# A change to a kernel

A Trainium2 kernel in Tile for eight cores. Each change is traced through the code before it is run; then its result is given, and at the end why.

## The inputs

From the reference program:

~~~python
D_MODEL = 1024
BATCH = 1
SEQ = 512
DEPTH = 1
ATTN_HEADS = 8
ATTN_HEAD_DIM = 64
ATTN_WIDTH = ATTN_HEADS * ATTN_HEAD_DIM
GMLP_GROUPS = 8
GMLP_GROUP_DIM = 64
GMLP_WIDTH = GMLP_GROUPS * GMLP_GROUP_DIM
MIX_WIDTH = ATTN_WIDTH + GMLP_WIDTH
IN_COLS = 3 * ATTN_WIDTH + 2 * GMLP_WIDTH
Q_BLOCK = 128
GMLP_CHUNK = 128
PEER_HEADS = 8
PEER_N_KEYS = 128
PEER_N_EXPERTS = PEER_N_KEYS * PEER_N_KEYS
PEER_QUERY_DIM = 256
PEER_HALF = PEER_QUERY_DIM // 2
PEER_TOPK = 16
PEER_TOKEN_BLOCK = 128
PLE_DIM = 256
LN_EPS = 1e-5
DEEPNORM_ALPHA = (2.0 * DEPTH) ** 0.25
DEEPNORM_BETA = (8.0 * DEPTH) ** -0.25
kernel_name = "hybrid_sb_attn_gmlp_peer_deepnorm"
_drawn_inputs = setup_float32
def setup_float32(seed: int = 0) -> dict:
    key = jax.random.key(0)
    ks = jax.random.split(key, 24)
    f32 = jnp.float32
    n = lambda k, shape, s: jax.random.normal(k, shape, f32) * s
    L = DEPTH
    return {
        "x": n(ks[0], (BATCH, SEQ, D_MODEL), 1.0),
        "p": n(ks[1], (DEPTH, BATCH, SEQ, PLE_DIM), 1.0),
        "w_in": n(ks[2], (L, D_MODEL, IN_COLS), D_MODEL ** -0.5),
        "attn_out_g": 1.0 + n(ks[3], (L, ATTN_WIDTH), 0.05),
        "gmlp_vn_g": 1.0 + n(ks[4], (L, GMLP_WIDTH), 0.05),
        "gmlp_vn_b": n(ks[5], (L, GMLP_WIDTH), 0.02),
        "gmlp_ws": n(ks[6], (L, GMLP_GROUPS, GMLP_CHUNK, GMLP_CHUNK), GMLP_CHUNK ** -0.5),
        "gmlp_bs": 1.0 + n(ks[7], (L, GMLP_GROUPS, GMLP_CHUNK), 0.1),
        "gmlp_out_g": 1.0 + n(ks[8], (L, GMLP_WIDTH), 0.05),
        "w_out": n(ks[9], (L, MIX_WIDTH, D_MODEL), MIX_WIDTH ** -0.5 * DEEPNORM_BETA),
        "ln1_g": 1.0 + n(ks[10], (L, D_MODEL), 0.05),
        "ln1_b": n(ks[11], (L, D_MODEL), 0.02),
        "peer_wq": n(ks[12], (L, D_MODEL, PEER_HEADS * PEER_QUERY_DIM), D_MODEL ** -0.5),
        "peer_subkeys": n(ks[13], (L, PEER_HEADS, 2, PEER_N_KEYS, PEER_HALF), PEER_HALF ** -0.5),
        "peer_u": n(ks[14], (L, PEER_N_EXPERTS, D_MODEL), D_MODEL ** -0.5),
        "peer_v": n(ks[15], (L, PEER_N_EXPERTS, D_MODEL), DEEPNORM_BETA),
        "ln2_g": 1.0 + n(ks[16], (L, D_MODEL), 0.05),
        "ln2_b": n(ks[17], (L, D_MODEL), 0.02),
        "ple_wproj": n(ks[18], (L, PLE_DIM, D_MODEL), PLE_DIM ** -0.5 * DEEPNORM_BETA),
        "ple_wgate": n(ks[19], (L, D_MODEL, D_MODEL), D_MODEL ** -0.5),
        "ple_bgate": n(ks[20], (L, D_MODEL), 0.02),
        "ln3_g": 1.0 + n(ks[21], (L, D_MODEL), 0.05),
        "ln3_b": n(ks[22], (L, D_MODEL), 0.02),
    }
def setup_float32(seed=0):
    import zlib
    import numpy as np
    out = dict(_drawn_inputs(seed))
    spreads = {}
    factors = {'gmlp_vn_b': 3.793, 'ln2_b': 2.969, 'ple_bgate': 29.207, 'ln3_b': 2.835}
    for name, (base, spread) in spreads.items():
        noise = np.random.default_rng([zlib.crc32(name.encode()), seed]).standard_normal(out[name].shape)
        drawn = base * np.exp(spread * noise) if base else spread * noise
        out[name] = __import__('jax').numpy.asarray(drawn.astype(out[name].dtype))
    for name, factor in factors.items():
        out[name] = (out[name] * factor).astype(out[name].dtype)
    return out
def setup_inputs():
    return {k: jnp.asarray(v).astype(jnp.bfloat16) for k, v in setup_float32(0).items()}
~~~

## The kernel

This version passes the check below.

~~~python
from concourse import mybir
import concourse.bass as bass
BF = mybir.dt.bfloat16
F32 = mybir.dt.float32
F16 = mybir.dt.float16
I32 = mybir.dt.int32
ALU = mybir.AluOpType
ACT = mybir.ActivationFunctionType
RG = [list(range(8))]
CORES = ("core_a", "core_b", "hbm")
ALPHA = 2.0 ** 0.25
EPS = 1e-5
def input_shard_spec():
    return {
        "p": (None, None, CORES, None),
        "gmlp_vn_g": (None, CORES),
        "gmlp_vn_b": (None, CORES),
        "gmlp_ws": (None, CORES, None, None),
        "gmlp_bs": (None, CORES, None),
        "peer_wq": (None, None, CORES),
        "peer_subkeys": (None, CORES, None, None, None),
        "peer_u": (None, CORES, None),
        "peer_v": (None, CORES, None),
    }
def kernel(tc, ins, outs):
    nc = tc.nc
    out = outs[0]
    pid = nc.sync.partition_id()
    with tc.tile_pool(name="sb", bufs=1) as sb, tc.psum_pool(name="ps", bufs=1) as ps:
        with tc.manual_schedule():
            _body(tc, nc, ins, out, pid, sb, ps)
def _body(tc, nc, ins, out, pid, sb, ps):
    def T(shape, dt, name, **kw):
        return sb.tile(shape, dt, name=name, **kw)
    def P(shape, dt, name, tag, bufs):
        return ps.tile(shape, dt, name=name, tag=tag, bufs=bufs)
    def Z(shape, name, dt=F32):
        return P(shape, dt, name, "z", 4)
    def M(shape, name, dt=F32):
        return P(shape, dt, name, "m", 2)
    def TP(shape, name, dt=BF):
        return P(shape, dt, name, "tp", 2)
    dma = nc.sync.dma_start
    def power(o, i, e, n=1):
        nc.gpsimd.tensor_tensor(out=o, in0=i, in1=expo[e][:, 0:n], op=ALU.pow)
    def variance(nm, v, pst):
        nc.vector.tensor_scalar(out=nm, in0=pst[:], scalar1=-1.0, scalar2=None, op0=ALU.mult)
        nc.vector.scalar_tensor_tensor(out=v, in0=pst[:, 0:1], scalar=nm[:, 0:1], in1=nm[:, 1:2], op0=ALU.mult, op1=ALU.subtract)
        nc.vector.tensor_scalar(out=v, in0=v, scalar1=EPS, scalar2=None, op0=ALU.add)
    from concourse.masks import make_identity
    idb = T([128, 128], BF, "idb")
    make_identity(nc, idb[:])
    warm = T([128, 512], BF, "warm", tag="e1")
    nc.vector.memset(warm[:], 0.0)
    nc.scalar.preload_act_table(ACT.Gelu)
    xf = T([128, 4, 1024], BF, "xf", tag="Fr")
    xs = ins["x"][0]
    win = T([128, 8, 8, 64], BF, "win", tag="or")
    w3 = ins["w_in"][0].rearrange("(k p) c -> p k c", p=128)
    def load_x(tt):
        dma(out=xf[:, tt, :], in_=xs[tt * 128:tt * 128 + 128, :])
    def load_win(slot, seg):
        dma(out=win[:, :, slot, :], in_=w3[:, :, bass.ds(pid * 64 + seg * 512, 64)])
    for t in range(4):
        load_x(t)
    load_win(0, 0)
    load_win(1, 1)
    load_win(3, 2)
    load_win(4, 4)
    load_win(2, 3)
    wor = T([128, 8, 1024], BF, "wor", tag="wor")
    wo2 = ins["w_out"][0].rearrange("(g s d) c -> g d s c", g=2, s=8)
    def load_wor(k):
        for g in range(2):
            dma(out=wor[g * 64:g * 64 + 64, k:k + 2, :], in_=wo2[g, :, k:k + 2, :])
    load_wor(0)
    load_wor(2)
    junk = T([8, 8], F16, "junk")
    junkf = T([8, 4], F32, "junkf")
    un = [T([128, 8, 1024], BF, f"un{i}") for i in range(2)]
    vw = [T([128, 8, 1024], BF, f"vw{i}") for i in range(2)]
    u3 = ins["peer_u"][0].rearrange("(a b) d -> b a d", b=128)
    v3 = ins["peer_v"][0].rearrange("(a b) d -> b a d", b=128)
    def load_u(lo, hi):
        for a in range(lo, hi):
            dma(out=un[a // 8][:, a % 8, :], in_=u3[:, a, :])
    wsn = T([128, 128], BF, "wsn")
    gb = T([32, 128], BF, "gb")
    gbo = T([8, 128], BF, "gbo")
    vng = T([128, 64], BF, "vng")
    vnb = T([128, 64], BF, "vnb")
    bsr = T([1, 128], BF, "bsr")
    x_nat = T([128, 512], BF, "x_nat", tag="x_nat")
    skn = T([128, 2, 128], BF, "skn", tag="skn")
    wqn = T([128, 8, 256], BF, "wqn", tag="oa1")
    def load_small():
        for dh in range(2):
            dma(out=x_nat[dh * 64:dh * 64 + 64, :], in_=xs[bass.ds(pid * 64, 64), dh * 512:dh * 512 + 512])
        dma(out=skn[:], in_=ins["peer_subkeys"][0, 0].rearrange("p n k -> n p k"))
        wq3 = ins["peer_wq"][0].rearrange("(k p) c -> p k c", p=128)
        for k in range(0, 8, 4):
            dma(out=wqn[:, k:k + 4, :], in_=wq3[:, k:k + 4, :])
    gdma = nc.gpsimd.dma_start
    rows = {}
    def load_rows(names):
        for nm, tag in names:
            r = T([128, 512], BF, "r_" + nm, tag=tag)
            for dh in range(2):
                dma(out=r[dh * 64:dh * 64 + 64, :], in_=ins[nm][0, dh * 512:dh * 512 + 512].partition_broadcast(64))
            rows[nm] = r
    def load_rows4(names):
        for nm, tag in names:
            r = T([128, 256], BF, "r_" + nm, tag=tag)
            for c in range(4):
                dma(out=r[c * 32:c * 32 + 32, :], in_=ins[nm][0, c * 256:c * 256 + 256].partition_broadcast(32))
            rows[nm] = r
    zneg = T([128, 128], BF, "zneg")
    nc.gpsimd.memset(zneg[:], 0.0)
    nc.gpsimd.affine_select(out=zneg[:], in_=zneg[:], compare_op=ALU.is_gt, fill=-30000.0, base=0, pattern=[[1, 128]], channel_multiplier=-1)
    ntri = T([128, 128], F16, "ntri")
    nc.gpsimd.memset(ntri[:], -1.0)
    nc.gpsimd.affine_select(out=ntri[:], in_=ntri[:], compare_op=ALU.is_ge, fill=0.0, base=0, pattern=[[-1, 128]], channel_multiplier=1)
    none_ = T([128, 128], F16, "none_")
    nc.gpsimd.memset(none_[:], -1.0)
    wmask = T([128, 128], BF, "wmask")
    nc.gpsimd.memset(wmask[:], 1.0)
    nc.gpsimd.affine_select(out=wmask[:], in_=wmask[:], compare_op=ALU.is_ge, fill=0.0, base=0, pattern=[[1, 128]], channel_multiplier=-1)
    onesel = T([128, 1], BF, "onesel")
    nc.gpsimd.memset(onesel[:], 1.0 / 512)
    ones1 = T([1, 64], BF, "ones1")
    nc.gpsimd.memset(ones1[:], 1.0)
    ones1h = T([1, 128], F16, "ones1h")
    nc.gpsimd.memset(ones1h[:], 1.0)
    expo = {-0.5: T([128, 4], F32, "expm")}
    nc.gpsimd.memset(expo[-0.5][:], -0.5)
    epst = T([128, 1], F32, "epst")
    nc.gpsimd.memset(epst[:], EPS)
    iotn = T([128, 128], I32, "iotn")
    nc.gpsimd.iota(iotn[:], [[1, 128]], base=0, channel_multiplier=0)
    gdma(out=gbo[:, 0:64], in_=ins["attn_out_g"][0].rearrange("(k p) -> k p", p=64))
    gdma(out=gbo[:, 64:128], in_=ins["gmlp_out_g"][0].rearrange("(k p) -> k p", p=64))
    gdma(out=wsn[:], in_=ins["gmlp_ws"][0, 0])
    gdma(out=bsr[:], in_=ins["gmlp_bs"][0])
    gdma(out=vng[:], in_=ins["gmlp_vn_g"][0].partition_broadcast(128))
    gdma(out=vnb[:], in_=ins["gmlp_vn_b"][0].partition_broadcast(128))
    for i, nm in enumerate(("ln1_g", "ln1_b", "ln2_g", "ln2_b")):
        gdma(out=gb[i * 8:i * 8 + 8, :], in_=ins[nm][0].rearrange("(k p) -> k p", p=128))
    iorep = T([128, 128, 16], F16, "iorep", tag="iorep")
    idh = T([128, 128], F16, "idh")
    nc.vector.tensor_copy(idh[:], idb[:])
    pairm = T([128, 128], F32, "pairm")
    for h in range(2):
        sl = slice(h * 64, h * 64 + 64)
        nc.vector.tensor_scalar(out=pairm[sl, :].rearrange("p (c t) -> p c t", c=2), in0=idb[sl, sl].unsqueeze(1).to_broadcast([64, 2, 64]), scalar1=1.0 / 1024, scalar2=None, op0=ALU.mult)
    redm = T([128, 2, 32], F16, "redm")
    selm = T([128, 2, 2, 128], F16, "selm")
    stall = T([128, 8, 8], F32, "stall")
    mixg = T([128, 8, 64], F16, "mixg")
    mixa = T([128, 8, 64], F16, "mixa")
    x1A = [T([128, 8, 4, 64], F16, f"x1A{i}") for i in range(2)]
    keyr = T([64, 8, 48], F16, "keyr")
    with tc.collective(replica_groups=RG, shared_outs=[t[:] for t in [stall, mixg, mixa] + x1A + [keyr]], sems=6) as cc:
        sems = list(cc.sems)
        def send(dst, src, **kw):
            s = sems.pop(0)
            inc = cc.remote_dma_broadcast_einops(dst, src, remote_sem=s, **kw)
            return lambda: cc.wait_inc(s, inc, acquire=[dst])
        pw = M([128, 512], "pw")
        def warm_up(n):
            for _ in range(n):
                nc.tensor.matmul(pw[:], warm[:, 0:128], warm[:], start=True, stop=True)
        def dummy(n):
            pd = TP([128, 512], "pd", F32)
            for _ in range(n):
                nc.tensor.matmul(pd[:], idb[:], wor[:, 0, 0:512], start=True, stop=True)
        warm_up(5)
        xT = T([128, 8, 512], BF, "xT", tag="gr01")
        for tt in range(4):
            px = Z([128, 8, 128], f"px{tt}", BF)
            for k in range(8):
                nc.tensor.transpose(px[:, k], xf[:, tt, k * 128:k * 128 + 128], idb[:])
            (nc.scalar.copy if tt == 1 else nc.vector.tensor_copy)(xT[:, :, tt * 128:tt * 128 + 128], px[:])
            warm_up((0, 0, 0, 4)[tt])
        psA = Z([128, 512], "psA")
        for k in range(8):
            nc.tensor.matmul(psA[:], win[:, k, 0:2, :], xT[:, k, :], start=k == 0, stop=k == 7)
        psV = M([128, 4, 128], "psV")
        for tt in range(4):
            for k in range(8):
                nc.tensor.matmul(psV[:, tt, :], xT[:, k, tt * 128:tt * 128 + 128], win[:, k, 3:5, :], start=k == 0, stop=k == 7)
        qT = T([128, 512], F16, "qT", tag="fs0")
        kT = T([128, 512], F16, "kT", tag="fs1")
        nc.vector.tensor_scalar(out=qT[0:64], in0=psA[0:64, :], scalar1=0.125, scalar2=None, op0=ALU.mult)
        for half in (1, 0):
            nc.vector.tensor_copy(kT[0:64, half * 256:half * 256 + 256], psA[64:128, half * 256:half * 256 + 256])
        gv = T([128, 4, 64], F16, "gv", tag="gv")
        nc.scalar.activation(gv[:], psV[:, :, 64:128], ACT.Gelu)
        nc.scalar.preload_act_table(ACT.Softplus)
        vh = T([128, 4, 64], F16, "vh", tag="vh")
        nc.vector.tensor_copy(vh[:], psV[:, :, 0:64])
        gu = T([128, 512], F16, "gu", tag="fs2")
        gst = T([128, 4, 2], F32, "gst")
        gsq = T([128, 4, 64], F32, "gsq", tag="e0")
        nc.vector.tensor_mul(gsq[:], gv[:], gv[:])
        nc.vector.tensor_reduce(out=gst[:, :, 0], in_=gv[:], axis=mybir.AxisListType.X, op=ALU.add)
        nc.vector.tensor_reduce(out=gst[:, :, 1], in_=gsq[:], axis=mybir.AxisListType.X, op=ALU.add)
        rstall = send(stall[:], gst[:].rearrange("p a b -> p (a b)"), repeat="R p f -> S p R f")
        load_small()
        dma(out=junkf[:], in_=gst[0:8, 0:2, 0:2].rearrange("p a b -> p (a b)"))
        load_wor(4)
        load_wor(6)
        load_u(0, 1)
        zt = [None] * 4
        sp = T([128, 4, 512], F16, "sp", tag="gr2")
        for j in (3, 2, 1, 0):
            w = 512 - 128 * j
            z = Z([128, w], f"z{j}")
            nc.tensor.matmul(z[:], kT[0:64, j * 128:j * 128 + 128], qT[0:64, j * 128:], start=True, stop=False, skip_group_check=True)
            nc.tensor.matmul(z[:, 0:128], idb[:], zneg[:], start=False, stop=True, skip_group_check=True)
            zt[j] = z
            nc.scalar.activation(sp[:, j, 0:w], z[:], ACT.Softplus)
        nc.scalar.preload_act_table(ACT.Exp)
        aT = T([128, 4, 512], F16, "aT", tag="gr3")
        psO = M([64, 512], "psO")
        nc.tensor.matmul(psO[:], warm[:, 0:64], warm[:], start=True, stop=False, skip_group_check=True)
        for i in (3, 2, 1, 0):
            w = 512 - 128 * i
            for j in range(3, i - 1, -1):
                wj = 512 - 128 * j
                off = (j - i) * 128
                nc.tensor.matmul(zt[i][:, off:off + wj], (ntri if i == j else none_)[:], sp[:, j, 0:wj], start=False, stop=j == i, skip_group_check=True)
            nc.scalar.activation(aT[:, i, 0:w], zt[i][:], ACT.Exp)
        pws = TP([128, 128], "pws")
        nc.tensor.transpose(pws[:], wsn[:], idb[:])
        pgo = TP([128, 8], "pgo")
        nc.tensor.transpose(pgo[:], gbo[:], idb[0:8, 0:8])
        psB = M([128, 512], "psB")
        for k in range(8):
            nc.tensor.matmul(psB[64:128, :], win[:, k, 2, :], xT[:, k, :], start=k == 0, stop=k == 7)
        rstall()
        gtot = T([128, 4, 2], F32, "gtot")
        nc.vector.tensor_reduce(out=gtot[:].rearrange("p a b -> p (a b)"), in_=stall[:].rearrange("p r f -> p f r"), axis=mybir.AxisListType.X, op=ALU.add)
        gmv = T([128, 4, 2], F32, "gmv")
        nc.vector.tensor_scalar(out=gmv[:], in0=gtot[:], scalar1=1.0 / 512, scalar2=None, op0=ALU.mult)
        gvar = T([128, 4], F32, "gvar")
        nc.vector.tensor_mul(gvar[:], gmv[:, :, 0], gmv[:, :, 0])
        nc.vector.scalar_tensor_tensor(out=gvar[:], in0=gmv[:, :, 1], scalar=EPS, in1=gvar[:], op0=ALU.add, op1=ALU.subtract)
        bsr2 = T([1, 2, 128], BF, "bsr2")
        for i in range(2):
            nc.vector.tensor_copy(bsr2[:, i, :], bsr[:])
        wT = T([128, 128], BF, "wT")
        nc.vector.tensor_mul(wT[:], pws[:], wmask[:])
        goT = T([128, 8], BF, "goT")
        nc.vector.tensor_copy(goT[:], pgo[:])
        grs = T([128, 4], F32, "grs")
        power(grs[:], gvar[:], -0.5, 4)
        vln = T([128, 4, 64], F16, "vln", tag="e0")
        for c in range(4):
            nc.vector.tensor_scalar(out=vln[:, c, :], in0=gv[:, c, :], scalar1=gmv[:, c, 0:1], scalar2=grs[:, c:c + 1], op0=ALU.subtract, op1=ALU.mult)
        for i in (3, 2, 1, 0):
            c0 = i * 128
            nc.tensor.matmul(psO[:, c0:], vh[:, i, :], aT[:, i, 0:512 - c0], start=False, stop=i == 0, skip_group_check=True)
        mixO = T([64, 512], F16, "mixO", tag="mixO")
        nc.scalar.preload_act_table(ACT.Gelu)
        nc.scalar.activation(gu[64:128, :], psB[64:128, :], ACT.Gelu)
        nc.vector.tensor_copy(mixO[:], psO[:])
        dma(out=junk[:], in_=mixO[0:8, 0:8])
        load_u(1, 2)
        rma = send(mixa[0:64], mixO[:], rearrange="R p (S t) -> S p R t")
        nc.vector.tensor_mul(vln[:], vln[:], vng[:].unsqueeze(1).to_broadcast([128, 4, 64]))
        vlh = T([128, 4, 64], F16, "vlh", tag="vlh")
        nc.vector.tensor_add(vlh[:], vln[:], vnb[:].unsqueeze(1).to_broadcast([128, 4, 64]))
        psk = TP([128, 2, 128], "psk")
        for pp in range(2):
            nc.tensor.transpose(psk[:, pp, :], skn[:, pp, :], idb[:])
        skT = T([128, 2, 128], BF, "skT", tag="skT")
        wqT = T([128, 2, 8, 128], BF, "wqT", tag="oa0")
        def key_proj(pp):
            pq = TP([128, 8, 128], "pq")
            for k in range(8):
                nc.tensor.transpose(pq[:, k, :], wqn[:, k, pp * 128:pp * 128 + 128], idb[:])
            nc.scalar.copy(wqT[:, pp], pq[:])
        key_proj(0)
        mixT = T([128, 512], F16, "mixT", tag="fs3")
        psG = [Z([128, 256], f"psG{i}") for i in range(2)]
        for i in range(2):
            nc.tensor.matmul(psG[i][64:128, :], ones1[:], bsr2[:].rearrange("p a b -> p (a b)"), start=True, stop=False, skip_group_check=True)
            for c in (2 * i, 2 * i + 1):
                nc.tensor.matmul(psG[i][64:128, (c % 2) * 128:(c % 2) * 128 + 128], vlh[:, c, :], wT[:], start=False, stop=c % 2 == 1, skip_group_check=True)
        def ft_mm(a):
            pu = Z([128, 8, 128], f"pu{a}", BF)
            for k in range(8):
                nc.tensor.transpose(pu[:, k, :], un[a // 8][:, a % 8, k * 128:k * 128 + 128], idb[:])
            return pu
        def ft_ev(a, pu, eng):
            (nc.vector.tensor_copy if eng == 0 else nc.scalar.copy)(un[a // 8][:, a % 8, :], pu[:].rearrange("p k b -> p (k b)"))
        def ft(a, eng):
            ft_ev(a, ft_mm(a), eng)
        rma()
        mix = (mixa, mixg)
        msq = T([128, 8, 64], BF, "msq", tag="e1")
        psP = [M([128, 512], f"psP{g}") for g in range(2)]
        mixs = T([128, 8, 64], F16, "mixs", tag="zz")
        rms = T([128, 2], F32, "rms")
        y1 = T([128, 512], F32, "y1", tag="yy")
        st1 = T([128, 2], F32, "st1")
        def gain(g):
            sl = slice(g * 64, g * 64 + 64)
            nc.vector.tensor_tensor(out=mixs[sl], in0=mix[g][sl], in1=goT[sl].unsqueeze(2).to_broadcast([64, 8, 64]), op=ALU.mult)
        def square(g):
            sl = slice(g * 64, g * 64 + 64)
            nc.vector.tensor_mul(msq[sl], mix[g][sl], mix[g][sl])
        def proj(g, s):
            sl = slice(g * 64, g * 64 + 64)
            for dh in range(2):
                nc.tensor.matmul(psP[g][dh * 64:dh * 64 + 64, :], mixs[sl, s, :], wor[sl, s, dh * 512:dh * 512 + 512], start=s == 0, stop=s == 7)
        def mean_sq(g):
            sl = slice(g * 64, g * 64 + 64)
            psS = TP([128, 1], f"psS{g}", F32)
            for s in range(8):
                for dh in range(2):
                    nc.tensor.matmul(psS[dh * 64:dh * 64 + 64, :], msq[sl, s, :], onesel[sl], start=s == 0, stop=s == 7)
            return psS
        def rms_of(g, psS):
            nc.vector.tensor_scalar(out=rms[:, g:g + 1], in0=psS[:], scalar1=EPS, scalar2=None, op0=ALU.add)
            power(rms[:, g:g + 1], rms[:, g:g + 1], -0.5)
        for i in range(2):
            nc.vector.tensor_mul(mixT[64:128, i * 256:i * 256 + 256], gu[64:128, i * 256:i * 256 + 256], psG[i][64:128, :])
        rmg = send(mixg[64:128], mixT[64:128, :], rearrange="R p (S t) -> S p R t")
        dma(out=junk[:], in_=mixT[64:72, 0:8])
        load_u(2, 12)
        gain(0)
        nc.vector.tensor_copy(skT[:], psk[:])
        ft(0, 1)
        key_proj(1)
        for s in range(3):
            proj(0, s)
        pu1 = ft_mm(1)
        ft_ev(1, pu1, 1)
        rmg()
        gain(1)
        square(0)
        square(1)
        ax = T([128, 512], F32, "ax", tag="tg")
        nc.vector.tensor_scalar(out=ax[:], in0=x_nat[:], scalar1=ALPHA, scalar2=None, op0=ALU.mult)
        for s in range(5):
            proj(0, s + 3)
            proj(1, s)
            if s == 1:
                rms_of(0, mean_sq(0))
            if s == 3:
                rms_of(1, mean_sq(1))
        nc.vector.scalar_tensor_tensor(out=ax[:], in0=psP[0][:], scalar=rms[:, 0:1], in1=ax[:], op0=ALU.mult, op1=ALU.add)
        for s in range(5, 8):
            proj(1, s)
        pgb = TP([128, 32], "pgb")
        nc.tensor.transpose(pgb[:], gb[:], idb[0:32, 0:32])
        nc.vector.scalar_tensor_tensor(out=y1[:], in0=psP[1][:], scalar=rms[:, 1:2], in1=ax[:], op0=ALU.mult, op1=ALU.add, accum_out=st1[:, 0:1])
        gbT = T([128, 32], F32, "gbT")
        nc.vector.tensor_copy(gbT[:], pgb[:])
        wp = T([128, 8, 256], F16, "wp", tag="ga", bufs=2)
        pwps = []
        for k2 in range(4):
            pwp = Z([128, 2, 256], "pwp")
            for kk in range(2):
                for pp in range(2):
                    nc.tensor.matmul(pwp[:, kk, pp * 128:pp * 128 + 128], wqT[:, pp, k2 * 2 + kk, :], skT[:, pp, :], start=True, stop=True)
            pwps.append(pwp)
        def wp_ev(k2, eng):
            (nc.vector.tensor_copy if eng == 0 else nc.scalar.copy)(wp[:, k2 * 2:k2 * 2 + 2, :], pwps[k2][:])
        wp_ev(0, 1)
        sq = T([128, 512], BF, "sq", tag="sq")
        nc.scalar.activation(sq[:], y1[:], ACT.Square, accum_out=st1[:, 1:2])
        wp_ev(1, 0)
        pus = {2: ft_mm(2)}
        pst = TP([128, 2], "pst1", F32)
        nc.tensor.matmul(pst[:], pairm[:], st1[:], start=True, stop=True)
        nm1 = T([128, 2], F32, "nm1")
        nvar1 = T([128, 1], F32, "nvar1")
        variance(nm1[:], nvar1[:], pst)
        rs1 = T([128, 1], F32, "rs1")
        power(rs1[:], nvar1[:], -0.5)
        wp_ev(2, 1)
        wp_ev(3, 0)
        ft_ev(2, pus[2], 1)
        for a in (3, 4, 5):
            pus[a] = ft_mm(a)
        ft_ev(3, pus[3], 1)
        z1 = T([128, 512], F16, "z1", tag="zz")
        for i in range(2):
            nc.vector.tensor_scalar(out=z1[:, i * 256:i * 256 + 256], in0=y1[:, i * 256:i * 256 + 256], scalar1=nm1[:, 0:1], scalar2=rs1[:], op0=ALU.add, op1=ALU.mult)
        ptx = [TP([128, 2, 2, 64], f"ptx{i}", F16) for i in range(2)]
        for c in range(4):
            nc.tensor.transpose(ptx[c // 2][:, c % 2], z1[:, c * 128:c * 128 + 128], idh[:])
        pus[6] = ft_mm(6)
        x1T = [T([128, 4, 64], F16, f"x1T{i}", tag=f"xxT{i}") for i in range(2)]
        rx = []
        for i in range(2):
            for c in range(2):
                for dh in range(2):
                    k = dh * 4 + i * 2 + c
                    g, b = gbT[:, k:k + 1], gbT[:, 8 + k:9 + k]
                    if i == 0:
                        nc.vector.tensor_scalar(out=x1T[i][:, 2 * dh + c, :], in0=ptx[i][:, c, dh], scalar1=g, scalar2=b, op0=ALU.mult, op1=ALU.add)
                    else:
                        nc.scalar.activation(x1T[i][:, 2 * dh + c, :], ptx[i][:, c, dh], ACT.Identity, bias=b, scale=g)
            rx.append(send(x1A[i][:], x1T[i][:], repeat="R p c t -> S p R c t"))
        def xk(k):
            return x1A[(k // 2) % 2], 2 * (k // 4) + k % 2
        KORD = (0, 1, 4, 5, 2, 3, 6, 7)
        ft_ev(4, pus[4], 0)
        ft_ev(5, pus[5], 1)
        ft_ev(6, pus[6], 0)
        for a in range(7, 12):
            ft(a, a % 2)
        rx[0]()
        rx[1]()
        nc.gpsimd.iota(iorep[:], [[1, 128], [0, 16]], base=0, channel_multiplier=0, allow_small_or_imprecise_dtypes=True)
        dma(out=junk[0:1], in_=x1A[1][0:1, 0, 0, 0:8])
        load_u(12, 16)
        load_rows((("ln1_g", "rg"), ("ln1_b", "rb")))
        x1n = T([128, 512], F32, "x1n", tag="yy2")
        nc.gpsimd.tensor_tensor(out=x1n[:], in0=z1[:], in1=rows["ln1_g"][:], op=ALU.mult)
        nc.gpsimd.tensor_tensor(out=x1n[:], in0=x1n[:], in1=rows["ln1_b"][:], op=ALU.add)
        for a in range(16):
            dma(out=vw[a // 8][:, a % 8, :], in_=v3[:, a, :])
        gh = T([128, 16, 8, 64], F16, "gh", tag="gh")
        def hstep(a):
            ph = Z([128, 512], "ph")
            for k in KORD:
                xa, sl = xk(k)
                nc.tensor.matmul(ph[:], un[a // 8][:, a % 8, k * 128:k * 128 + 128], xa[:, :, sl, :], start=k == 0, stop=k == 7)
            nc.scalar.activation(gh[:, a].rearrange("p r t -> p (r t)"), ph[:], ACT.Gelu)
        psc = [Z([128, 256], f"psc{i}") for i in range(4)]
        for tt in range(4):
            for k in KORD:
                xa, sl = xk(k)
                for u in range(2):
                    nc.tensor.matmul(psc[tt][u * 64:u * 64 + 64, :], xa[:, 2 * tt + u, sl, :], wp[:, k, :], start=k == 0, stop=k == 7)
        pk = T([128, 4, 2, 128], F32, "pk", tag="ob0")
        top = T([128, 4, 2, 16], F32, "top")
        pk2a = T([128, 4, 2, 128], F32, "pk2a", tag="ob1")
        for tt in range(4):
            nc.vector.scalar_tensor_tensor(
                out=pk[:, tt].bitcast(I32), in0=psc[tt][:].rearrange("p (b c) -> p b c", b=2).bitcast(I32),
                scalar=-128, in1=iotn[:].unsqueeze(1).to_broadcast([128, 2, 128]), op0=ALU.bitwise_and, op1=ALU.bitwise_or)
            for pp in range(2):
                nc.vector.max(out=top[:, tt, pp, 0:8], in_=pk[:, tt, pp])
            for pp in range(2):
                nc.vector.match_replace(out=pk2a[:, tt, pp], in_to_replace=top[:, tt, pp, 0:8], in_values=pk[:, tt, pp], imm_value=-3.0e38)
            for pp in range(2):
                nc.vector.max(out=top[:, tt, pp, 8:16], in_=pk2a[:, tt, pp])
        for a in range(0, 3):
            hstep(a)
        ti = top[:].bitcast(I32)
        ia = T([128, 4, 16], I32, "ia")
        ib = T([128, 4, 16], I32, "ib")
        nc.vector.tensor_scalar(out=ia[:], in0=ti[:, :, 0, :], scalar1=127, scalar2=7, op0=ALU.bitwise_and, op1=ALU.logical_shift_left)
        nc.vector.tensor_scalar(out=ib[:], in0=ti[:, :, 1, :], scalar1=127, scalar2=None, op0=ALU.bitwise_and)
        mx = T([128, 4], F32, "mx")
        nc.vector.tensor_add(mx[:], top[:, :, 0, 0], top[:, :, 1, 0])
        v1 = T([128, 4, 16], F32, "v1")
        nc.vector.tensor_sub(v1[:], top[:, :, 0, :], mx[:].unsqueeze(2).to_broadcast([128, 4, 16]))
        groups = ((0, 1, 16), (1, 1, 8), (2, 2, 5), (4, 4, 3), (8, 8, 1))
        NC_ = 54
        cand = T([128, 4, NC_], F32, "cand", tag="fs3")
        code = T([128, 4, NC_], I32, "code", tag="mixO")
        o = 0
        for i0, ni, nj in groups:
            for dst, s1, s2, op in ((cand, v1[:], top[:, :, 1, :], ALU.add), (code, ia[:], ib[:], ALU.bitwise_or)):
                nc.vector.tensor_tensor(
                    out=dst[:, :, o:o + ni * nj].rearrange("p h (i j) -> p h i j", i=ni),
                    in0=s1[:, :, i0:i0 + ni].unsqueeze(3).to_broadcast([128, 4, ni, nj]),
                    in1=s2[:, :, 0:nj].unsqueeze(2).to_broadcast([128, 4, ni, nj]), op=op)
            o += ni * nj
        gexp = T([128, 4, NC_], F32, "gexp", tag="x_nat")
        nc.scalar.activation(gexp[:], cand[:], ACT.Exp)
        nc.scalar.preload_act_table(ACT.Gelu)
        for a in range(3, 7):
            hstep(a)
            ft(9 + a, 1)
        th = T([128, 4, 16], F32, "th")
        def top16(dst, src, imm):
            tmp = T([128, 4, NC_], F32, "c2", tag="fs2")
            for p0 in (0, 2):
                for tt in (p0, p0 + 1):
                    nc.vector.max(out=dst[:, tt, 0:8], in_=src[:, tt])
                for tt in (p0, p0 + 1):
                    nc.vector.match_replace(out=tmp[:, tt], in_to_replace=dst[:, tt, 0:8], in_values=src[:, tt], imm_value=imm)
                for tt in (p0, p0 + 1):
                    nc.vector.max(out=dst[:, tt, 8:16], in_=tmp[:, tt])
        top16(th, cand, -3.0e38)
        msk = T([128, 4, NC_], F32, "msk", tag="e0")
        nc.vector.tensor_tensor(out=msk[:], in0=cand[:], in1=th[:, :, 15:16].to_broadcast([128, 4, NC_]), op=ALU.is_ge)
        nc.vector.tensor_mul(msk[:], msk[:], gexp[:])
        key = msk
        nc.vector.scalar_tensor_tensor(
            out=key[:].rearrange("p a b -> p (a b)").bitcast(I32), in0=msk[:].rearrange("p a b -> p (a b)").bitcast(I32), scalar=-16384,
            in1=code[:].rearrange("p a b -> p (a b)"), op0=ALU.bitwise_and, op1=ALU.bitwise_or)
        k16 = T([128, 4, 16], F32, "k16")
        top16(k16, key, -1.0)
        ki = k16[:].bitcast(I32)
        abi = T([128, 4, 2, 16], I32, "abi")
        nc.vector.tensor_scalar(out=abi[:, :, 0, :], in0=ki, scalar1=16383, scalar2=7, op0=ALU.bitwise_and, op1=ALU.logical_shift_right)
        nc.vector.tensor_scalar(out=abi[:, :, 1, :], in0=ki, scalar1=127, scalar2=None, op0=ALU.bitwise_and)
        graw = T([128, 4, 16], F32, "graw")
        nc.vector.tensor_scalar(out=graw[:].bitcast(I32), in0=ki, scalar1=-16384, scalar2=None, op0=ALU.bitwise_and)
        gz = T([128, 4], F32, "gz")
        nc.vector.tensor_reduce(out=gz[:], in_=graw[:], axis=mybir.AxisListType.X, op=ALU.add)
        nc.vector.reciprocal(gz[:], gz[:])
        keys = T([64, 4, 2, 3, 16], F16, "keys")
        for u in range(2):
            sl = slice(u * 64, u * 64 + 64)
            nc.vector.tensor_copy(keys[:, :, u, 0:2, :], abi[sl])
            nc.vector.tensor_mul(keys[:, :, u, 2, :], graw[sl], gz[sl].unsqueeze(2).to_broadcast([64, 4, 16]))
        rkey = send(keyr[:], keys[:].rearrange("p u w v k -> p (u w) (v k)"), rearrange="R q S f -> S q R f")
        rkey()
        dma(out=junk[0:1], in_=keyr[0:1, 0, 0:8])
        wgt = T([128, 8, 1024], BF, "wgt", tag="wor")
        wg3 = ins["ple_wgate"][0].rearrange("(k p) c -> p k c", p=128)
        for k in range(8):
            dma(out=wgt[:, k, :], in_=wg3[:, k, :])
        bgr = T([1, 128], BF, "bgr", tag="tg")
        dma(out=bgr[:], in_=ins["ple_bgate"][:, bass.ds(pid * 128, 128)])
        wgs = T([128, 8, 128], BF, "wgs", tag="fs0")
        dma(out=wgs[:], in_=wg3[:, :, bass.ds(pid * 128, 128)])
        pn = T([64, 256], BF, "pn")
        dma(out=pn[:], in_=ins["p"][0, 0])
        load_rows4((("ln2_g", "r1"), ("ln2_b", "r2"), ("ln3_g", "rg"), ("ln3_b", "rb")))
    Gr01 = T([128, 2, 8, 16, 16], F16, "Gr01", tag="gr01")
    Gr = [Gr01[:, 0], Gr01[:, 1]] + [T([128, 8, 16, 16], F16, f"Gr{i}", tag=f"gr{i}")[:] for i in (2, 3)]
    csb = [T([1, 8, 128], F16, f"csb{i}", tag=("yy", "csb1")[i]) for i in range(2)]
    Frt = T([128, 4, 1024], F16, "Frt", tag="Fr")
    Ort = T([128, 2, 8, 256], BF, "Ort", tag="or")
    with tc.collective(replica_groups=RG, shared_outs=[Gr01[:], Gr[2], Gr[3], Frt[:], Ort[:], csb[0][:], csb[1][:]], sems=21) as cc:
        sems = list(cc.sems)
        kv = T([64, 3, 8, 16], F16, "kv", tag="kv")
        nc.vector.tensor_copy(kv[:], keyr[:].rearrange("p r (v k) -> p v r k", v=3))
        pkt = TP([128, 3, 64], "pkt", F16)
        for v in range(3):
            nc.tensor.transpose(pkt[:, v, :], kv[:, v].rearrange("p r k -> p (r k)"), idh[0:64, 0:64])
        kT3 = T([128, 3, 64], F16, "kT3")
        nc.vector.tensor_copy(kT3[:], pkt[:])
        hstep(7)
        hstep(8)
        box = {}
        def cs1():
            gbp = T([128, 8, 2], F16, "gbp")
            for v in range(2):
                nc.vector.tensor_copy(gbp[:, :, v], gbT[:, 16 + 8 * v:24 + 8 * v])
            e2 = T([1, 2], BF, "e2")
            nc.vector.memset(e2[:, 0:1], 0.0)
            nc.vector.memset(e2[:, 1:2], 1.0)
            pcs = TP([128, 2], "pcs", F32)
            for k in range(8):
                nc.tensor.matmul(pcs[:], wgs[:, k, :], gbp[:, k, :], start=k == 0, stop=False)
            nc.tensor.matmul(pcs[:], bgr[:], e2[:], start=False, stop=True)
            csl = T([128, 2], F16, "csl")
            nc.scalar.copy(csl[:], pcs[:])
            box["csl"] = csl
        def cs2():
            csl = box["csl"]
            pct = TP([1, 2, 128], "pct", F16)
            for v in range(2):
                nc.tensor.transpose(pct[:, v], csl[:, v:v + 1], idh[:])
            csr = T([1, 2, 128], F16, "csr")
            nc.scalar.copy(csr[:], pct[:])
            rcs = [send2(cc, sems, csb[v][:], csr[:, v], repeat="R p f -> S p R f") for v in range(2)]
            box["rcs"] = rcs
        rG = []
        nc.gpsimd.memset(selm[:], 0.0)
        nc.gpsimd.memset(redm[:], 0.0)
        pair4 = T([128, 128], F32, "pair4", tag="pairm")
        def selm_fill():
            for u in range(2):
                nc.vector.tensor_reduce(out=redm[:, u, u * 16:u * 16 + 16], in_=idb[:].rearrange("p (r q) -> p q r", r=8), axis=mybir.AxisListType.X, op=ALU.max)
            for c in range(4):
                sl = slice(c * 32, c * 32 + 32)
                nc.vector.tensor_scalar(out=pair4[sl, :].rearrange("p (c t) -> p c t", c=4), in0=idb[sl, sl].unsqueeze(1).to_broadcast([32, 4, 32]), scalar1=1.0 / 1024, scalar2=None, op0=ALU.mult)
            for nm in ("ln2_g", "ln2_b"):
                nc.vector.tensor_scalar(out=rows[nm][:], in0=rows[nm][:], scalar1=ALPHA, scalar2=None, op0=ALU.mult)
            for h in range(2):
                for c2 in range(2):
                    nc.vector.tensor_copy(selm[:, h, c2, :].rearrange("p (d c t) -> p d c t", d=2, c=2)[:, :, c2, :], idb[:].rearrange("p (d h t) -> p d h t", d=2, h=2)[:, :, h, :])
        x1h = T([128, 512], F16, "x1h", tag="zz")
        wpj = T([128, 2, 1024], BF, "wpj", tag="iorep")
        def make_at(tt, cuts, at=None):
            if at is None:
                rG[tt]()
                at = T([128, 16, 8, 16], F16, "at", tag="ga", bufs=2)
            grv = Gr[tt].rearrange("p r a t -> p a r t")
            for lo, hi in zip(cuts[:-1], cuts[1:]):
                nc.vector.tensor_tensor(out=at[:, lo:hi], in0=gh[:, lo:hi, :, tt * 16:tt * 16 + 16], in1=grv[:, lo:hi], op=ALU.mult)
            return at
        for tt in range(4):
            oa = T([128, 128, 16], F16, "oa", tag=f"oa{tt % 2}")
            ob = T([128, 128, 16], F16, "ob", tag=f"ob{tt % 2}")
            def bc(v):
                return kT3[:, v, tt * 16:tt * 16 + 16].unsqueeze(1).to_broadcast([128, 128, 16])
            nc.vector.tensor_tensor(out=oa[:], in0=iorep[:], in1=bc(0), op=ALU.is_equal)
            nc.vector.tensor_tensor(out=ob[:], in0=iorep[:], in1=bc(1), op=ALU.is_equal)
            nc.vector.tensor_tensor(out=oa[:], in0=oa[:], in1=bc(2), op=ALU.mult)
            gs = T([128, 8, 16, 16], F16, "gs", tag="ga", bufs=2)
            for q in range(4):
                pg = (TP if q % 2 == 0 else M)([128, 4, 128], "pg", F32)
                for t in range(4):
                    nc.tensor.matmul(pg[:, t, :], ob[:, :, q * 4 + t], oa[:, :, q * 4 + t], start=True, stop=True)
                nc.scalar.copy(gs[:].rearrange("p s a t -> p (s a) t")[:, :, q * 4:q * 4 + 4], pg[:].rearrange("p t a -> p a t"))
            rG.append(send2(cc, sems, Gr[tt], gs[:], rearrange="R p S a t -> S p R a t"))
            if tt == 3:
                nc.scalar.mul(x1h[:], x1n[:], ALPHA)
                at0 = make_at(0, (0, 8, 12))
            for a in ((9, 10), (11, 12), (13, 14), (15,))[tt]:
                hstep(a)
                if a == 13:
                    cs1()
                if a == 14:
                    cs2()
        dma(out=wpj[:], in_=ins["ple_wproj"][0].rearrange("(k p) c -> p k c", p=128))
        make_at(0, (12, 15, 16), at0)
        rF = []
        def v_step(tt, at, hooks):
            last = tt == 3
            pf0 = Z([128, 512], "pf0")
            if last:
                pf1 = [Z([128, 256], f"pf1{i}") for i in range(2)]
            else:
                pf1 = [Z([128, 512], "pf1")]
            n1 = len(pf1)
            w1 = 512 // n1
            fs = T([128, 2, 512], F16, "fs", tag=f"fs{tt % 2}")
            def mm0(a):
                nc.tensor.matmul(pf0[:], at[:, a].rearrange("p r t -> p (r t)"), vw[a // 8][:, a % 8, 0:512], start=a == 0, stop=a == 15)
            def mm1(a):
                for i in range(n1):
                    nc.tensor.matmul(pf1[i][:], at[:, a].rearrange("p r t -> p (r t)"), vw[a // 8][:, a % 8, 512 + i * w1:512 + i * w1 + w1], start=a == 0, stop=a == 15)
            if last:
                for a in range(16):
                    mm0(a)
                    if a % 2 == 0 and a // 2 in hooks:
                        hooks[a // 2]()
                nc.scalar.copy(fs[:, 0], pf0[:])
                rF.append(send2(cc, sems, Frt[:, tt, 0:512], fs[:, 0], rearrange="R (S q) f -> S (R q) f"))
                for i in range(2):
                    for a in range(16):
                        nc.tensor.matmul(pf1[i][:], at[:, a].rearrange("p r t -> p (r t)"), vw[a // 8][:, a % 8, 512 + i * w1:512 + i * w1 + w1], start=a == 0, stop=a == 15)
                    nc.vector.tensor_copy(fs[:, 1, i * w1:i * w1 + w1], pf1[i][:])
                    rF.append(send2(cc, sems, Frt[:, tt, 512 + i * w1:512 + i * w1 + w1], fs[:, 1, i * w1:i * w1 + w1], rearrange="R (S q) f -> S (R q) f"))
            else:
                for a in range(16):
                    mm0(a)
                    mm1(a)
                    if a in hooks:
                        hooks[a]()
                nc.vector.tensor_copy(fs[:, 0], pf0[:])
                nc.scalar.copy(fs[:, 1], pf1[0][:])
                rF.append(send2(cc, sems, Frt[:, tt], fs[:].rearrange("p d f -> p (d f)"), rearrange="R (S q) f -> S (R q) f"))
        def wproj1():
            ppT = TP([128, 2, 64], "ppT")
            for k in range(2):
                nc.tensor.transpose(ppT[:, k, :], pn[:, k * 128:k * 128 + 128], idb[0:64, 0:64])
            pT = T([128, 2, 64], BF, "pT")
            nc.vector.tensor_copy(pT[:], ppT[:])
            return pT
        def gate_rows():
            for w in box["rcs"]:
                w()
            box["cm"] = T([128, 1024], F16, "cm", tag="oa0")
            for i in range(2):
                pcm = M([128, 512], "pcm")
                nc.tensor.matmul(pcm[:], ones1h[:], csb[0][:].rearrange("p r f -> p (r f)")[:, i * 512:i * 512 + 512], start=True, stop=True)
                nc.scalar.mul(box["cm"][:, i * 512:i * 512 + 512], pcm[:], 1.0 / 1024)
        def gate_bias():
            pgb_ = M([128, 256], "pgbias")
            for c in range(4):
                nc.tensor.matmul(pgb_[c * 32:c * 32 + 32, :], ones1h[:, 0:32], csb[1][:].rearrange("p r f -> p (r f)")[:, c * 256:c * 256 + 256], start=True, stop=True, tile_position=(0, c * 32))
            box["gbias"] = T([128, 256], F32, "gbias", tag="tg")
            nc.scalar.copy(box["gbias"][:], pgb_[:])
        pph = T([128, 2, 256], F16, "pph", tag="sq")
        def wproj2(pT, h):
            pps = M([128, 256], "pps")
            for k in range(2):
                for c in range(4):
                    nc.tensor.matmul(pps[c * 32:c * 32 + 32, :], pT[:, k, h * 32:h * 32 + 32], wpj[:, k, c * 256:c * 256 + 256], start=k == 0, stop=k == 1, tile_position=(0, c * 32))
            nc.scalar.mul(pph[:, h], pps[:], 0.5)
        class Tail:
            pass
        def t0(h):
            o = Tail()
            o.pr = M([128, 256], "pr")
            for c2 in range(2):
                nc.tensor.matmul(o.pr[:], selm[:, h, c2, :], x1h[:, c2 * 256:c2 * 256 + 256], start=c2 == 0, stop=False, skip_group_check=True)
            rF[2 * h]()
            add_f(o, h, 0, range(4), False)
            return o
        def add_f(o, h, u, cs, stop):
            for c in cs:
                nc.tensor.matmul(o.pr[c * 32:c * 32 + 32, :], redm[:, u, :], Frt[:, 2 * h + u, c * 256:c * 256 + 256], start=False, stop=stop, tile_position=(0, c * 32), skip_group_check=True)
        def t1(h, o):
            rF[2 * h + 1]()
            if h == 0:
                add_f(o, h, 1, range(4), True)
            else:
                add_f(o, h, 1, range(2), True)
                rF[4]()
                add_f(o, h, 1, range(2, 3), True)
                wproj2(box["p"], 1)
                keep_warm(1)
                rF[5]()
                add_f(o, h, 1, range(3, 4), True)
            o.st = T([128, 2], F32, f"stt{h}")
            o.y = T([128, 256], F16, f"y2{h}", tag=("mixO", "kv")[h])
            nc.vector.tensor_scalar(out=o.y[:], in0=o.pr[:], scalar1=1.0, scalar2=0.0, op0=ALU.mult, op1=ALU.add, accum_out=o.st[:, 0:1])
            sq = T([128, 256], BF, "sqt", tag="skn")
            nc.scalar.activation(sq[:], o.y[:], ACT.Square, accum_out=o.st[:, 1:2])
        def stats(o, nm):
            pst = TP([128, 2], "pstt", F32)
            nc.tensor.matmul(pst[:], pair4[:], o.st[:], start=True, stop=True)
            o.nm = T([128, 2], F32, f"nm{nm}")
            o.nv = T([128, 1], F32, f"nv{nm}")
            o.rs = T([128, 1], F32, f"rs{nm}")
            variance(o.nm[:], o.nv[:], pst)
        def t2(h, o):
            pt = TP([128, 2, 4, 32], "ptt", F16)
            for cc_ in range(2):
                nc.tensor.transpose(pt[:, cc_].rearrange("p c t -> p (c t)"), o.y[:, cc_ * 128:cc_ * 128 + 128], idh[:])
            o.xT = T([128, 2, 4, 32], F16, f"x2T{h}", tag=f"xxT{h}")
            nc.vector.tensor_copy(o.xT[:], pt[:])
        def t2s(h, o):
            stats(o, f"{h}a")
            power(o.rs[:], o.nv[:], -0.5)
        def t2b(h, o):
            o.pgt = M([128, 256], "pgt")
            for k in range(8):
                for c in range(4):
                    nc.tensor.matmul(o.pgt[c * 32:c * 32 + 32, :], o.xT[:, k % 2, k // 2, :], wgf[:, k, c * 256:c * 256 + 256], start=k == 0, stop=k == 7, tile_position=(0, c * 32), skip_group_check=True)
        def t3(h, o):
            o.z = T([128, 256], F32, f"z2{h}", tag=("e0", "e1")[h])
            nc.vector.scalar_tensor_tensor(out=o.z[:], in0=o.y[:], scalar=o.nm[:, 0:1], in1=rows["ln2_g"][:], op0=ALU.add, op1=ALU.mult)
            tg = T([128, 256], F32, f"tgt{h}", tag="x_nat")
            nc.vector.scalar_tensor_tensor(out=tg[:], in0=o.pgt[:], scalar=o.rs[:], in1=box["gbias"][:], op0=ALU.mult, op1=ALU.add)
            nc.scalar.activation(tg[:], tg[:], ACT.Tanh, scale=0.5)
            if h == 1:
                nc.scalar.preload_act_table_set("natural_log_exp_and_others")
            nc.vector.scalar_tensor_tensor(out=o.z[:], in0=o.z[:], scalar=o.rs[:], in1=rows["ln2_b"][:], op0=ALU.mult, op1=ALU.add)
            nc.vector.scalar_tensor_tensor(out=tg[:], in0=tg[:], scalar=1.0, in1=pph[:, h, :], op0=ALU.add, op1=ALU.mult)
            o.y3 = T([128, 256], F32, f"y3{h}", tag=("fs2", "fs3")[h])
            nc.vector.scalar_tensor_tensor(out=o.y3[:], in0=o.z[:], scalar=1.0, in1=tg[:], op0=ALU.mult, op1=ALU.add, accum_out=o.st[:, 0:1])
            nc.vector.scalar_tensor_tensor(out=o.z[:], in0=o.y3[:], scalar=1.0, in1=o.y3[:], op0=ALU.mult, op1=ALU.mult, accum_out=o.st[:, 1:2])
        def t4(h, o):
            stats(o, f"{h}b")
            if h == 0:
                power(o.rs[:], o.nv[:], -0.5)
            else:
                nc.scalar.activation(o.rs[:], o.nv[:], ACT.Ln)
                nc.scalar.activation(o.rs[:], o.rs[:], ACT.Exp, scale=-0.5)
            nc.vector.scalar_tensor_tensor(out=o.y3[:], in0=o.y3[:], scalar=o.nm[:, 0:1], in1=rows["ln3_g"][:], op0=ALU.add, op1=ALU.mult)
            ob_ = T([128, 256], BF, f"obt{h}", tag=("vlh", "skT")[h])
            nc.vector.scalar_tensor_tensor(out=ob_[:], in0=o.y3[:], scalar=o.rs[:], in1=rows["ln3_b"][:], op0=ALU.mult, op1=ALU.add)
            ov = out[0].rearrange("(r h t) (c f) -> h c t r f", r=8, h=2, c=4)
            n = 2 + 2 * h
            w = 128 // n
            rO = [send2(cc, sems, Ort[i * w:i * w + w, h], ob_[i * w:i * w + w], repeat="R p f -> S p R f") for i in range(n)]
            for i in range(n):
                rO[i]()
                for c in range(4 * i // n, 4 * (i + 1) // n):
                    dma(out=ov[h, c], in_=Ort[c * 32:c * 32 + 32, h])
        wgf = wgt[:].rearrange("p k c -> p (k c)").bitcast(F16).rearrange("p (k c) -> p k c", k=8)
        def fold_gate(k0):
            for k in range(k0, k0 + 4):
                nc.vector.scalar_tensor_tensor(out=wgf[:, k, :], in0=wgt[:, k, :], scalar=gbT[:, 16 + k:17 + k], in1=box["cm"][:], op0=ALU.mult, op1=ALU.subtract)
        nxt = {}
        nc.scalar.preload_act_table(ACT.Tanh)
        for tt in range(4):
            if tt < 3:
                nxt[tt + 1] = make_at(tt + 1, (0, 8, 16))
            hooks = {}
            if tt == 0:
                selm_fill()
                hooks[2] = gate_rows
                hooks[3] = lambda: fold_gate(0)
            if tt == 1:
                hooks[2] = lambda: box.__setitem__("p", wproj1())
                hooks[3] = lambda: fold_gate(4)
                hooks[5] = gate_bias
                hooks[8] = lambda: wproj2(box["p"], 0)
                hooks[12] = lambda: box.__setitem__("t", t0(0))
            if tt == 2:
                hooks[4] = lambda: t1(0, box["t"])
                hooks[7] = lambda: t2(0, box["t"])
                hooks[8] = lambda: t2s(0, box["t"])
                hooks[10] = lambda: t2b(0, box["t"])
                hooks[13] = lambda: t3(0, box["t"])
            if tt == 3:
                hooks[2] = lambda: t4(0, box["t"])
            v_step(tt, at0 if tt == 0 else nxt[tt], hooks)
        def keep_warm(n):
            pd = Z([128, 512], "pd2")
            for _ in range(n):
                nc.tensor.matmul(pd[:], idb[:], vw[0][:, 0, 0:512], start=True, stop=True)
        o = t0(1)
        t1(1, o)
        keep_warm(1)
        t2(1, o)
        t2s(1, o)
        t2b(1, o)
        t3(1, o)
        t4(1, o)
def send2(cc, sems, dst, src, **kw):
    s = sems.pop(0)
    inc = cc.remote_dma_broadcast_einops(dst, src, remote_sem=s, **kw)
    return lambda: cc.wait_inc(s, inc, acquire=[dst])
~~~

## The check

Each version is built for the chip and then run in the instruction-level simulator with its race detector on. The run must end, and the outputs must be finite and agree with the reference within bounds. A version can fail by a data race, a semaphore race, a deadlock, NaN or inf, wrong values, a read of memory that it has not written, or a refusal by the build. The simulator fills memory that was never written with NaN and refuses most reads of bytes that still belong to an earlier tile. Tile gives a tile its slot at its first write; tiles of one tag take their slots in the order in which the code first writes them, while other ready work may be reordered; a deadlock over slots is found when the kernel is built.

## Change 1, to the kernel above

~~~diff
--- before.py
+++ after.py
@@ -125,7 +125,7 @@
     wmask = T([128, 128], BF, "wmask")
     nc.gpsimd.memset(wmask[:], 1.0)
     nc.gpsimd.affine_select(out=wmask[:], in_=wmask[:], compare_op=ALU.is_ge, fill=0.0, base=0, pattern=[[1, 128]], channel_multiplier=-1)
-    onesel = T([128, 1], BF, "onesel")
+    onesel = T([128, 1], F32, "onesel")
     nc.gpsimd.memset(onesel[:], 1.0 / 512)
     ones1 = T([1, 64], BF, "ones1")
     nc.gpsimd.memset(ones1[:], 1.0)
@@ -314,16 +314,15 @@
             sl = slice(g * 64, g * 64 + 64)
             for dh in range(2):
                 nc.tensor.matmul(psP[g][dh * 64:dh * 64 + 64, :], mixs[sl, s, :], wor[sl, s, dh * 512:dh * 512 + 512], start=s == 0, stop=s == 7)
-        def mean_sq(g):
-            sl = slice(g * 64, g * 64 + 64)
-            psS = TP([128, 1], f"psS{g}", F32)
-            for s in range(8):
+        msr = T([128, 64], F32, "msr")
+        psS = TP([128, 2], "psS", F32)
+        def mean_sq():
+            for g in range(2):
+                sl = slice(g * 64, g * 64 + 64)
                 for dh in range(2):
-                    nc.tensor.matmul(psS[dh * 64:dh * 64 + 64, :], msq[sl, s, :], onesel[sl], start=s == 0, stop=s == 7)
-            return psS
-        def rms_of(g, psS):
-            nc.vector.tensor_scalar(out=rms[:, g:g + 1], in0=psS[:], scalar1=EPS, scalar2=None, op0=ALU.add)
-            power(rms[:, g:g + 1], rms[:, g:g + 1], -0.5)
+                    nc.tensor.matmul(psS[dh * 64:dh * 64 + 64, g:g + 1], msr[sl], onesel[sl], start=True, stop=True)
+            nc.vector.tensor_scalar(out=rms[:], in0=psS[:], scalar1=EPS, scalar2=None, op0=ALU.add)
+            power(rms[:], rms[:], -0.5, 2)
         for i in range(2):
             nc.vector.tensor_mul(mixT[64:128, i * 256:i * 256 + 256], gu[64:128, i * 256:i * 256 + 256], psG[i][64:128, :])
         rmg = send(mixg[64:128], mixT[64:128, :], rearrange="R p (S t) -> S p R t")
@@ -335,24 +334,22 @@
         key_proj(1)
         for s in range(3):
             proj(0, s)
-        pu1 = ft_mm(1)
-        ft_ev(1, pu1, 1)
         rmg()
         gain(1)
         square(0)
         square(1)
+        nc.vector.tensor_reduce(out=msr[:], in_=msq[:].rearrange("p s t -> p t s"), axis=mybir.AxisListType.X, op=ALU.add)
         ax = T([128, 512], F32, "ax", tag="tg")
         nc.vector.tensor_scalar(out=ax[:], in0=x_nat[:], scalar1=ALPHA, scalar2=None, op0=ALU.mult)
         for s in range(5):
             proj(0, s + 3)
             proj(1, s)
-            if s == 1:
-                rms_of(0, mean_sq(0))
             if s == 3:
-                rms_of(1, mean_sq(1))
+                mean_sq()
         nc.vector.scalar_tensor_tensor(out=ax[:], in0=psP[0][:], scalar=rms[:, 0:1], in1=ax[:], op0=ALU.mult, op1=ALU.add)
         for s in range(5, 8):
             proj(1, s)
+        ft(1, 1)
         pgb = TP([128, 32], "pgb")
         nc.tensor.transpose(pgb[:], gb[:], idb[0:32, 0:32])
         nc.vector.scalar_tensor_tensor(out=y1[:], in0=psP[1][:], scalar=rms[:, 1:2], in1=ax[:], op0=ALU.mult, op1=ALU.add, accum_out=st1[:, 0:1])
@@ -386,6 +383,7 @@
         for a in (3, 4, 5):
             pus[a] = ft_mm(a)
         ft_ev(3, pus[3], 1)
+        ft_ev(4, pus[4], 1)
         z1 = T([128, 512], F16, "z1", tag="zz")
         for i in range(2):
             nc.vector.tensor_scalar(out=z1[:, i * 256:i * 256 + 256], in0=y1[:, i * 256:i * 256 + 256], scalar1=nm1[:, 0:1], scalar2=rs1[:], op0=ALU.add, op1=ALU.mult)
@@ -408,8 +406,7 @@
         def xk(k):
             return x1A[(k // 2) % 2], 2 * (k // 4) + k % 2
         KORD = (0, 1, 4, 5, 2, 3, 6, 7)
-        ft_ev(4, pus[4], 0)
-        ft_ev(5, pus[5], 1)
+        ft_ev(5, pus[5], 0)
         ft_ev(6, pus[6], 0)
         for a in range(7, 12):
             ft(a, a % 2)
~~~

### Trace

**Step 1. The diff, hunk by hunk.**
- Hunk 1: `onesel` goes from BF to F32, `[128, 1]`, written by the same gpsimd memset.
- Hunk 2: adds `msr` (`[128, 64]` F32, SBUF, own tag). The two tiles `psS0`, `psS1` become one `psS = TP([128, 2], "psS", F32)`, tag `tp`. `mean_sq` issues four fp32 matmuls, and one add and one `power` cover both columns of `rms`.
- Hunk 3: the block of `ft_mm(1)`/`ft_ev(1)` moves from before `rmg()` to after the last `proj`, as `ft(1, 1)` (tag `z`). A vector reduce `msq` → `msr` is added. `mean_sq()` runs once, at `s == 3`.
- Hunk 4: `ft_ev(4, ...)` moves to ScalarE, before `z1`.
- Hunk 5: `ft_ev(4, pus[4], 0)` goes; `ft_ev(5, ...)` moves to VectorE.

**Step 2. `onesel` in F32.** Its only reader is `mean_sq`. There lhsT is `msr[sl]`, F32 `[64, 64]`, and rhs is `onesel[sl]`, F32 `[64, 1]`; the types agree. An fp32 pair already goes through the array in `matmul(pst[:], pairm[:], st1[:])`. The output is fp32 in PSUM. The value 1/512 is exact, so the scaling is unchanged.

**Step 3. Who writes `msr`?** `square(0)` writes `msq[0:64]`, `square(1)` writes `msq[64:128]`, both on VectorE. Then `tensor_reduce(out=msr[:], in_=msq[:].rearrange("p s t -> p t s"))` sums 8 slots s for each of 64 tokens. All 128 partitions are written before the first matmul reads them, and Tile tracks the dependency. The output is F32, so no low-precision accumulation arises. Tag `e1` was `warm` and becomes `msq` at `square(0)`; its next tile is `z21` in the tail, far behind the reduce.

**Step 4. Arithmetic.** Previously 8 matmuls accumulated sum over s and over the 64 partitions d. Now the vector sums s and one matmul sums d. For g=0, dh=0, `psS[t, 0]` = Σ_d msr[d, t]/512; dh=1 repeats it at partitions 64..127. For g=1, column 1 uses partitions 64..127. This is the same mean. `power(rms[:], rms[:], -0.5, 2)` takes `expo[-0.5][:, 0:2]` from a `[128, 4]` tile, SBUF only, so GpSimd may run it.

**Step 5. Do the four `start=True` flags erase anything?** All four outputs share one bank. The g=1, dh=0 matmul clears the bits of the bank on partitions 0..63, where column 0 already holds its result. The Trainium skill's page on PSUM says that only bits are cleared, not data, and each output here is a single-matmul group. Nothing later accumulates onto column 0, so the flags do no harm.

**Step 6. Which part of the array does each matmul use?** By hand:
- g=0, dh=0: operands at partitions 0..63, output partitions 0..63, column 0.
- g=0, dh=1: rows 0..63, output 64..127, column 0.
- g=1, dh=0: rows 64..127, output 0..63, column 1.
- g=1, dh=1: rows 64..127, output 64..127, column 1.

Can the first and third overlap in time? Both are TensorE, so no semaphore stands between them; queue order alone applies. The Trainium skill's TensorE page says matmuls in different row groups run concurrently, with starts a few ns apart, and that only their order of completion is kept. The first and third name the same bank and quadrants 0 and 1; the second and fourth share quadrants 2 and 3. The PSUM page says different row tiles may not access one bank at the same time and that software must order them; it measures wrong sums silently at 1-2 columns and an error from 4. Different columns of the bank do not separate them.

Was that so before? `psS0` took row tile 0 and `psS1` took row tile 64, each in its own `tp` tile, hence in its own bank, with `proj` calls between them. `psP[0]` and `psP[1]` likewise are two `M` tiles, one per row tile. In the score tiles, `kT[0:64]` and `idb` with K=128 share rows 0..63, so they are not disjoint row tiles; the `ones1` row and `vlh` in `psG` also overlap in rows. The merged `psS` is the place where disjoint row tiles meet in one bank. Tile serializes pairs of different engines in a bank, but two TensorE writes get queue order only. No printed line inserts a wait between g=0 and g=1. The suspicion stands as an unordered bank access.

**Step 7. `tp` slots.** First writes run `psk`, `pq` (pp=0), `pq` (pp=1), `psS`, `pgb`, `pst1`. `psS` is declared before the second `pq` but first written at `s == 3`, and the slot comes at first write. It needs two of the three before it freed, `psk` by `tensor_copy(skT[:], psk[:])` and the two `pq` tiles by their ScalarE copies; all are issued earlier. `psS` is freed by the vector add before `pgb`'s successor needs it. No cycle.

**Step 8. `z` slots.** The order is `psG0`, `psG1`, `pu0`, `pu1`, four `pwp`, `pu2`..`pu5`, `pu6`, `pu7`. `pu1` keeps its place in this order. The four `pwp` wait for `psG0`, `psG1` (read by the `mixT` multiplies), `pu0` and `pu1` (ScalarE copies, before `wp_ev(0, 1)`). `pu4` waits for `wp_ev(2, 1)`, which precedes the new `ft_ev(4, ..., 1)` on ScalarE. `pu6` waits for `ft_ev(2)`, `pu8` for `ft_ev(4)` and `pu9` for `ft_ev(5)`, all issued before. No wait points backwards.

**Step 9. Folded bytes of `un`.** `ft(1, 1)` reads `un[0][:, 1]`, loaded by `load_u(1, 2)`, and writes it back before `hstep(1)`. `ft_ev(4)` and `ft_ev(5)` still precede `hstep(4)` and `hstep(5)`. On VectorE `ft_ev(5)` stands beside `ft_ev(4)`'s old place, and PSUM to SBUF copies are legal on both engines.

**Step 10. Space.** Adding the printed SBUF tags, padded to 32 B, in groups: `idb`, `e1`, `Fr`, `or`, `wor` 34048; `un` and `vw` 65536; the small loads, `x_nat`, `skn`, `oa1`, row tags, masks and constants down to `x1A` and `keyr` 29344; `gr01`, `fs0` and `fs1` 12288; the attention and mixing tiles up to `gbT` 24704; `ga` through `yy2` 12384; `gh`, `ob0`, `ob1` 24576; the selection tiles and the rest 8416. That gives about 211296 B without `msr`. `msr` adds 256, about 211552 against about 212,800. `onesel` stays within its 32 B pad. The new tile fits.

**Step 11. Consumers of `rms`.** The update of `ax` with `rms[:, 0:1]` follows `mean_sq()` in code and waits on GpSimd's `power`; `y1` reads column 1 after that. Both columns are written by then.

**Step 12. Weighing.** Data flow, slots, types, space and arithmetic close. What remains is step 6: row tiles 0 and 64 write one PSUM bank and the same quadrants back to back, with nothing but issue order between them. Operands are ready together after one reduce, so the overlap is likely on every schedule. The forecast is a PSUM bank conflict reported as a race; the doubt is whether the detector models conflicts between two TensorE writes, since otherwise the values would come out right.

Verdict before the run: it fails with a data race (chance of passing: 34 in 100).

### Result

The version failed with a data race.

~~~text
concourse.bass_interp.WorkerRaceCondition: Worker process crashed during simulation: 1 (exit code 1), 2 (exit code 1), 4 (exit code 1), 5 (exit code 1), 6 (exit code 1), 7 (exit code 1), 8 (exit code 1)
Worker 1 raised bass_rust.PsumBankConflict: PSUM bank conflict (core 0): PE WRITE(psS_433) and the earlier PE WRITE(psS_433) both use PSUM bank 7, partitions 0-31, and nothing orders them: the earlier instruction is PE instruction #337 and engine PE is only synchronized with PE instructions through #292. PSUM collision: two Tensor Engine matmuls from different row tiles (stationary operands at SBUF partitions 0 and 64, tiling mode 64x64) write the same PSUM bank quadrant (partitions 0-63 and 0-63) without ordering. The PE array runs different row tiles of one tiling mode concurrently; on trn2  [cut]
Prior Instruction I-499 :  PE Matmult wait:S[Activation_88]>=14 out=[dt.float32@psS_433_set:[[2, 64], [1, 1]]] in=[dt.float32@onesel_156_set:[[1, 64], [1, 1]], dt.float32@msr_432_set:[[64, 64], [1, 64]]] start_tensor_calc=True stop_tensor_calc=True tile_size=(64, 64) tile_position=(0, 0)  layer=timed_kernel
Current Instruction I-501 :  PE Matmult out=[dt.float32@psS_433_set+1:[[2, 64], [1, 1]]] in=[dt.float32@onesel_156_set+64:[[1, 64], [1, 1]], dt.float32@msr_432_set+4096:[[64, 64], [1, 64]]] start_tensor_calc=True stop_tensor_calc=True tile_size=(64, 64) tile_position=(64, 0)  layer=timed_kernel
Prior Instruction Traceback:
File "kernel.py", line 31, in kernel
_body(tc, nc, ins, out, pid, sb, ps)
File "kernel.py", line 348, in _body
mean_sq()
File "kernel.py", line 323, in mean_sq
nc.tensor.matmul(psS[dh * 64:dh * 64 + 64, g:g + 1], msr[sl], onesel[sl], start=True, stop=True)
~~~

## Trying a fix

Step 6 found this: I-499 (rows 0..63, column 0) and I-501 (rows 64..127, column 1) write `psS_433`, bank 7, unordered. Each row tile needs its own bank again. The printed `psP[0]` and `psP[1]` already have that, so only the merged `psS` is mended.

~~~diff
--- before.py
+++ after.py
@@ -316,11 +316,11 @@
                 nc.tensor.matmul(psP[g][dh * 64:dh * 64 + 64, :], mixs[sl, s, :], wor[sl, s, dh * 512:dh * 512 + 512], start=s == 0, stop=s == 7)
         msr = T([128, 64], F32, "msr")
-        psS = TP([128, 2], "psS", F32)
         def mean_sq():
             for g in range(2):
                 sl = slice(g * 64, g * 64 + 64)
+                psS = TP([128, 1], f"psS{g}", F32)
                 for dh in range(2):
-                    nc.tensor.matmul(psS[dh * 64:dh * 64 + 64, g:g + 1], msr[sl], onesel[sl], start=True, stop=True)
-            nc.vector.tensor_scalar(out=rms[:], in0=psS[:], scalar1=EPS, scalar2=None, op0=ALU.add)
+                    nc.tensor.matmul(psS[dh * 64:dh * 64 + 64, :], msr[sl], onesel[sl], start=True, stop=True)
+                nc.vector.tensor_scalar(out=rms[:, g:g + 1], in0=psS[:], scalar1=EPS, scalar2=None, op0=ALU.add)
             power(rms[:], rms[:], -0.5, 2)
         for i in range(2):
~~~

Each `psS` tile now holds one row tile's outputs; the two `tp` tiles either lie in different banks or are separated by the vector add that frees the first. Their slots come from `psk` and the `pq` tiles, whose copies are issued earlier, and both adds precede `pgb`'s reader. PSUM stays at 4 + 2 + 2 banks and SBUF is unchanged. One `power` still covers both columns. What remains is a fault in the moved `ft` calls that the race hid, which steps 8 and 9 make unlikely. Chance of passing: 90 in 100.

The patched version passed the check.

The passing run confirms that separate `psS` tiles remove the conflict and that the race hid no second fault that the check reports; the patched version was not run on a chip. The patch cures the fault. It gives up the change's single add over both columns, but keeps one `power` and the reduce. "Each row tile needs its own bank" is too strict: a bank may also pass from one row tile to the other behind a wait. The moved `ft` lines were not tested alone.

## Why change 1 failed

The Trainium skill's PSUM page decides the case: matmuls from different row tiles may not write one bank and quadrant at the same time, and software has to order them. The `g:g + 1` columns do not help, because the conflict goes by bank and quadrant.

In the passing kernel `psS0` and `psS1` were two tiles of tag `tp`, which has two slots. Either they took separate banks, or the second took the first one's bank only after the vector add had read it.

The values could come out wrong on a chip too: the page measured silently wrong sums at 1-2 fp32 columns, and these outputs have one. This kernel itself was not run on a chip.

The trace in hindsight. Step 6 decided it: its list of row and column positions led to the pair that the message names.

Step 6 also says "only their order of completion is kept". False: the TensorE page has matmuls monotone in start and in end. They overlap nonetheless, so the finding stands. Its "hence in its own bank" is not assured for `psS0` and `psS1` either: two tiles of one tag can share a slot one after the other, with the release between them.

The byte total of step 10 recounts to 211296, and 211552 with `msr`.

The result settles the doubt of step 12: the detector does model two PE writes from different row tiles. The patched version keeps the moved `ft` lines and passed.

To carry over. When small matmuls that had separate PSUM tiles are merged into columns of one tile, check the start partitions of their stationary operands: disjoint row tiles of one tiling mode writing one bank and quadrant are unordered, whatever columns they use, unless a wait or an explicit drain stands between them.
